# A change to a kernel

A Trainium2 kernel in raw Bass. Each change is traced through the code before it is run; then its result is given, and at the end why.

## The inputs

From the reference program:

~~~python
D_MODEL = 1024
BATCH = 1
SEQ = 256
DEPTH = 2
MEM_LEN = 256
D_FF = 2816
LN_EPS = 1e-5
RMS_EPS = 1e-6
ROPE_THETA = 10000.0
DEEPNORM_ALPHA = (2 * DEPTH) ** 0.25
DEEPNORM_BETA = (8 * DEPTH) ** -0.25
Q_BLOCK = 128
NEG_INF = -1e30
N_BRANCHES = 4
GMLP_CHUNK = 128
GMLP_GROUPS = 4
GMLP_WIDTH = 512
GMLP_GROUP_DIM = GMLP_WIDTH // GMLP_GROUPS
CONV_WIDTH = 512
CONV_K = 3
MLA_HEADS = 8
MLA_Q_RANK = 256
MLA_KV_RANK = 128
MLA_NOPE = 64
MLA_ROPE = 32
MLA_V = 64
NSA_HEADS = 8
NSA_KV_GROUPS = 2
NSA_HPG = NSA_HEADS // NSA_KV_GROUPS
NSA_DIM = 64
NSA_KV_WIDTH = NSA_KV_GROUPS * NSA_DIM
CMP_BLOCK = 32
CMP_STRIDE = 16
SLC_BLOCK = 64
SLC_TOPK = 8
WINDOW = 512
XATTN_HEADS = 4
XATTN_DIM = 128
IN_SPLITS = (GMLP_WIDTH, GMLP_WIDTH,
             CONV_WIDTH, CONV_WIDTH, CONV_WIDTH,
             MLA_Q_RANK, MLA_KV_RANK, MLA_ROPE,
             NSA_HEADS * NSA_DIM) + (NSA_KV_WIDTH,) * 6 + (NSA_HEADS * 3,) + (D_MODEL,) * N_BRANCHES
IN_WIDTH = sum(IN_SPLITS)
def setup_inputs(seed=0):
    out = dict(first_inputs(seed))
    for name, value in second_inputs(seed + 1).items():
        if name != "x":
            out[name + "_2"] = value
    return out
def setup_inputs(seed=0):
    import zlib
    import numpy as np
    out = dict(_drawn_inputs(seed))
    spreads = {}
    factors = {'b_in': 5.232,
     'gmlp_ln_g': 8.0,
     'gmlp_ln_b': 8.0,
     'gmlp_bs': 8.0,
     'mla_qnorm_g': 8.0,
     'mla_kvnorm_g': 8.0,
     'nsa_pe_k': 25.384,
     'nsa_pe_v': 8.0,
     'ple_norm_2': 14.339,
     'gla_gate_bias_2': 3.507,
     'gla_head_norm_2': 3.908,
     'lru_conv_b_2': 3.083,
     'lru_ba_2': 64.0,
     'lru_bx_2': 42.167,
     'hgrn_lb_logits_2': 8.0,
     'hgrn_head_norm_2': 2.842}
    for name, (base, spread) in spreads.items():
        noise = np.random.default_rng([zlib.crc32(name.encode()), seed]).standard_normal(out[name].shape)
        drawn = base * np.exp(spread * noise) if base else spread * noise
        out[name] = __import__('jax').numpy.asarray(drawn.astype(out[name].dtype))
    for name, factor in factors.items():
        out[name] = (out[name] * factor).astype(out[name].dtype)
    return out
~~~

## The kernel

This version passes the check below. Parts that the changes do not touch are left out, as marked.

~~~python
from contextlib import ExitStack
import numpy as np
import concourse.bass as bass
from concourse import mybir
P = 128
F32 = mybir.dt.float32
F32R = mybir.dt.float32r
BF16 = mybir.dt.bfloat16
ACT = mybir.ActivationFunctionType
ALU = mybir.AluOpType
AX = mybir.AxisListType
D = 1024
T = 256
DC = D // P
TT = T // P
FF = 2816
FC = FF // P
DEPTH = 2
ALPHA = float((2 * DEPTH) ** 0.25)
LN_EPS, RMS_EPS = 1e-5, 1e-6
# ... lines 21 to 23 left out
Z_U, Z_V, Z_CB, Z_CC, Z_CH, Z_N = 14, 18, 22, 26, 30, 34
Z_GATES = 4 * DC
# ... lines 26 to 31 left out
def count_blocks():
    ffn = 3 * FC
    first = (2 * ffn + Z_N + 3 + Z_GATES + 4 * 4 + DC
# ... lines 35 to 102 left out
    after = (p[None] > p[:, None]) * NEG
# ... lines 104 to 107 left out
class Tally:
    def __init__(self):
        self.n, self.it, self.per = {}, None, {}
    def value(self, key):
        v = self.n.get(key, 0)
        return v if self.it is None else self.it * self.per[key] + v
    def up(self, key, k=1):
        self.n[key] = self.n.get(key, 0) + k
        return self.value(key)
# ... lines 117 to 126 left out
def build_program(nc, stream, small, table, masks, mix_w, mix_b, wcmp, x_in, mem_in, p_in, out):
# ... lines 128 to 131 left out
    with ctx:
        def sb(name, shape, dt=F32):
            return ctx.enter_context(nc.sbuf_tensor(name, shape, dt))
        def sem(name):
# ... lines 136 to 139 left out
        X = sb("X", [P, DC, T])
        XH = sb("XH", [P, DC, T], F32R)
        XL = sb("XL", [P, DC, T], F32R)
        W8 = sb("W8", [P, DC, T])
        M = sb("M", [P, DC, T])
        Z = sb("Z", [P, Z_N, T])
        G = sb("G", [P, 2, DC, T])
        BH = sb("BH", [P, DC, T], F32R)
        BL = sb("BL", [P, DC, T], F32R)
# ... lines 149 to 159 left out
        S1 = sb("S1", [P, T])
        S2 = sb("S2", [P, 512])
        S3 = sb("S3", [P, 512])
        S4 = sb("S4", [P, 512])
# ... lines 164 to 175 left out
        Y = ctx.enter_context(nc.psum_tensor("Y", [P, 4, 512], F32))
# ... lines 177 to 179 left out
        chunk_ready = sem("chunk_ready")
        bank_taken = [sem(f"bank_taken{i}") for i in range(RING)]
        small_landed, x_landed, wcmp_landed = sem("small_landed"), sem("x_landed"), sem("wcmp_landed")
        mix_landed, in_landed = sem("mix_landed"), sem("in_landed")
        act_step, dve_step = sem("act_step"), sem("dve_step")
        dve_act, dve_pe, act_dve, act_pe = sem("dve_act"), sem("dve_pe"), sem("act_dve"), sem("act_pe")
        scores_ready, pt_ready, o_ready, o_taken, y_ready = (sem("scores_ready"), sem("pt_ready"), sem("o_ready"),
                                                             sem("o_taken"), sem("y_ready"))
        out_stored, pool_const = sem("out_stored"), sem("pool_const")
        def col(name, i=0, k=1):
            a = cols[name][0]
            return SM[:, a + i:a + i + k]
# ... lines 192 to 194 left out
        ONES, IDF = tab("ones"), tab("ident")
# ... lines 196 to 206 left out
        def nsa_unit(u):
# ... lines 208 to 210 left out
            return dict(q=Z[s, Z_Q + c, :], k=Z[s, k, :], v=lambda kt: VSW[:, 2 * br + kt, s], row=64 * g, width=64, c=c,
                        first=False, last=u % 4 == 3, opens=u % 4 == 0, gate=3 * (4 * g + c) + 1 + br, scale=0.125, full=False)
        def cross_unit(h):
            return dict(q=Z[:, 4 + h, :], k=Z[:, h, :], v=lambda kt: Z[:, 8 + 2 * kt:10 + 2 * kt, :].rearrange(
                "p a t -> p (a t)")[:, h * P:h * P + P], row=0, width=P, c=h, first=True, last=True, opens=True, gate=None,
                scale=P ** -0.5, full=True)
        block = ctx.enter_context(nc.Block())
        @block.sync
        def _(sp):
# ... lines 220 to 234 left out
        def _(pool):
            pool.memset(ZB[:, :], 0.0).then_inc(pool_const, 1)
            pool.memset(EPS[:, 0:1], LN_EPS).then_inc(pool_const, 1)
            pool.memset(EPS[:, 1:2], RMS_EPS).then_inc(pool_const, 1)
            pool.memset(EPS[:, 2:3], 1.0).then_inc(pool_const, 1)
            def low(j):
                r, s = j % RAW, j % SPLIT
                pool.tensor_tensor(wl[:, s, :], raw[:, r, :], wh[:, s, :].bitcast(F32), ALU.subtract).then_inc(lo_done, 1)
# ... lines 243 to 251 left out
        def _(pe):
            t = Tally()
            t.n.update(block=0, chunk=0)
            def claim():
                m = t.n["chunk"]
                t.up("chunk")
                b = m % RING
                if m >= RING:
                    pe.wait_ge(bank_taken[b], t.value(("round", b)))
                t.up(("round", b))
                return R[:, b, :]
# ... lines 263 to 266 left out
            def three(o, w, hi, lo, start, stop, begins=False, end=None):
# ... lines 268 to 272 left out
                if end is not None:
                    i.then_inc(end, 1)
            def dense(hi, lo, k_tiles=DC, ready=None):
                s = weights()
                for j in range(8 // k_tiles):
                    o = claim()
                    for k in range(k_tiles):
                        if ready is not None and j == 0:
                            ready(k)
                        a = (j * k_tiles + k) * P
                        three(o[:, 0:T], (slice(None), s, slice(a, a + P)), hi[:, k, :], lo[:, k, :], k == 0,
                              k == k_tiles - 1, begins=j == 0 and k == 0, end=chunk_ready if k == k_tiles - 1 else None)
            def tokens_major(hi, lo, per=2, tiles=DC):
                o = [claim(), claim()]
                for b in range(tiles // per):
                    s = weights()
                    for kk in range(per):
                        k = b * per + kk
                        for tt in range(TT):
                            last = k == tiles - 1
# ... lines 293 to 299 left out
                            if last:
                                i.then_inc(chunk_ready, 1)
            def from_dve(k=1):
                pe.wait_ge(dve_pe, t.up(dve_pe, k))
            def from_act(k=1):
                pe.wait_ge(act_pe, t.up(act_pe, k))
            def taken(m):
# ... lines 307 to 313 stand in the diff
                    dense(XH, XL, ready=ready)
                    dense(XH, XL)
                def down(f, end=None):
                    from_dve()
                    s = weights()
# ... lines 319 to 326 stand in the diff
                        up_pair()
                        down(j)
                    t.leave((FC - 2) // 4)
                up_pair()
                down(FC - 2)
                down(FC - 1, end=y_ready)
            def stats(n, wait):
                o = claim()
                for c in range(n[0]):
                    wait(c)
                    i = pe.matmul(o[:, 0:T], ONES, n[1](c), start=c == 0, stop=c == n[0] - 1, skip_group_check=True)
                i.then_inc(chunk_ready, 1)
            def norm(n, src, mean, wait=None):
# ... lines 340 to 345 stand in the diff
                    for tt in range(TT):
                        i = pe.matmul(S[:, tt * T:tt * T + T], a["q"][:, tt * P:tt * P + P], a["k"], start=True, stop=True,
                                      skip_group_check=True)
# ... lines 349 to 387 left out
            def mixer(l):
# ... lines 389 to 396 left out
                last = t.n["chunk"] - 1
                taken(last)
                for c in (Z_KS, Z_KW, Z_Q, Z_Q + 1, Z_Q + 2, Z_Q + 3):
                    pe.matmul(claim()[:, 0:T], tab("perm64"), Z[:, c, :], start=True, stop=True).then_inc(chunk_ready, 1)
# ... lines 401 to 403 left out
                i.then_inc(chunk_ready, 1)
# ... lines 405 to 409 left out
                i.then_inc(chunk_ready, 1)
# ... lines 411 to 421 left out
                for g in range(2):
# ... lines 423 to 425 left out
                    i.then_inc(chunk_ready, 1)
                from_dve()
                pe.matmul(claim()[:, 0:CMP], tab("perm64"), KC[:, 0, :], start=True, stop=True).then_inc(chunk_ready, 1)
                from_dve()
                pe.matmul(claim()[:, 0:P], tab("sel16", CMP), VCs[:, :], start=True, stop=True).then_inc(chunk_ready, 1)
                from_dve()
                for tt in range(TT):
                    for g in range(2):
# ... lines 434 to 439 left out
                        i.then_inc(chunk_ready, 1)
# ... lines 441 to 444 left out
                i.then_inc(chunk_ready, 1)
# ... lines 446 to 454 left out
                for tt in range(TT):
# ... lines 456 to 459 left out
                    pe.matmul(o, h, wl[sl], start=False, stop=True).then_inc(chunk_ready, 1)
                from_dve()
                pe.matmul(claim()[:, 0:T], tab("place", 64), S1[0:64, :], start=True, stop=True).then_inc(chunk_ready, 1)
                norm(4, lambda c: Z[:, Z_V + c, :], True, lambda c: None)
                from_dve(4)
                for tt in range(TT):
# ... lines 466 to 468 left out
                    i.then_inc(chunk_ready, 1)
                from_act(2)
                VT = W8[:, 4:8, :].rearrange("p (a b) t -> p a (b t)", a=2)
                for g in range(4):
                    o = claim()
                    a = g * P
                    for tt in range(TT):
                        c = slice(tt * P, tt * P + P)
                        pe.matmul(o[:, c], ONES[0:1, :], BSR[:, a:a + P], start=True, stop=False, skip_group_check=True)
                        i = pe.matmul(o[:, c], VT[:, tt, g * P:g * P + P], WS[:, g, :], start=False, stop=True,
                                      skip_group_check=True)
                    i.then_inc(chunk_ready, 1)
# ... lines 481 to 487 left out
                for u in range(0, 16, 4):
                    units[u]["before"] = lambda c=u // 4: pe.matmul(
                        Y[:, 3, 0:T], VCB[:, c, :], S4[:, 0:T], start=True, stop=False, skip_group_check=True)
                attention(units, lambda u: dense(XH, XL))
                for b in range(2):
# ... lines 493 to 516 stand in the diff
                    dense(XH, XL, ready=split_ready if j == 0 else None)
                taken(t.n["chunk"] - 1)
                gu = cols["gate_up"][0]
                for j in range(2):
                    pe.matmul(claim()[:, 0:T], SM[0:16, gu + j * P:gu + j * P + P], Z[0:16, c["lr"], :], start=True,
                              stop=True).then_inc(chunk_ready, 1)
# ... lines 523 to 528 left out
                i.then_inc(chunk_ready, 1)
# ... lines 530 to 532 left out
                for n in range(4):
# ... lines 534 to 538 left out
                    i.then_inc(chunk_ready, 1)
                from_dve()
                ST = Z[:, 30:34, :].rearrange("p n (c v) -> p n c v", c=2)
                for h in range(4):
# ... lines 543 to 546 left out
                    i.then_inc(chunk_ready, 1)
                for j in range(2):
                    o = claim()
                    from_act()
                    pe.matmul(o, ONES, W8[:, 2 * j:2 * j + 2, :].rearrange("p a t -> p (a t)"), start=True,
                              stop=True).then_inc(chunk_ready, 1)
                from_dve()
                s = weights()
                for j in range(8):
# ... lines 556 to 565 stand in the diff
                for _ in range(2):
                    tokens_major(XH, XL)
                KT = G[:, 0, :, :].rearrange("p (t c) k -> p t (c k)", t=2)
                V = G[:, 1, :, :].rearrange("p (t c) k -> p t (c k)", t=2)
                for tt in range(TT):
                    for b in range(2):
# ... lines 572 to 576 left out
                        i.then_inc(chunk_ready, 1)
                from_act()
                for n in range(4):
                    s = slice(64 * (n % 2), 64 * (n % 2) + 64)
                    for b in range(2):
                        o = claim()
                        for h in range(4):
                            k = slice((4 * b + h) * P, (4 * b + h) * P + P)
                            i = pe.matmul(o[:, h * P:h * P + P], KT[s, n // 2, k], V[s, n // 2, k], start=True, stop=True,
                                          skip_group_check=True)
                        i.then_inc(chunk_ready, 1)
# ... lines 588 to 592 left out
                    i.then_inc(y_ready, 1)
                for j in range(4):
                    o = claim()
                    from_act()
# ... lines 597 to 637 stand in the diff
            t = Tally()
            t.n.update(hi=0, chunk=0, begun=1)
            def split_next():
                n = t.n["hi"]
                if t.it is None and n >= NB:
                    return
                act.wait_ge(raw_landed[n % RAW], t.up(("raw", n % RAW), 16))
                if n >= SPLIT:
                    act.wait_ge(block_begun, t.up("begun"))
                t.up("hi")
                act.activation(wh[:, n % SPLIT, :], raw[:, n % RAW, :], ACT.Copy).then_inc(hi_done, 1)
            def step(i):
                i.then_inc(act_step, 1)
                act.wait_ge(act_step, t.up(act_step))
            def give_dve(i):
                i.then_inc(act_dve, 1)
                act.wait_ge(act_dve, t.up(act_dve))
            def give_pe(i):
                i.then_inc(act_pe, 1)
                act.wait_ge(act_pe, t.up(act_pe))
            def from_dve(k=1):
                act.wait_ge(dve_act, t.up(dve_act, k))
            def chunk():
                m = t.n["chunk"]
                act.wait_ge(chunk_ready, t.up("chunk"))
                t.up(("round", m % RING))
                return m, R[:, m % RING, :]
            def skip(k):
                for _ in range(k):
                    m = t.n["chunk"]
                    t.up("chunk")
                    t.up(("round", m % RING))
            def take(i, m, wait=True):
                i.then_inc(bank_taken[m % RING], 1)
                if wait:
                    act.wait_ge(bank_taken[m % RING], t.value(("round", m % RING)))
            def ffn():
                def hidden(j):
                    m, o = chunk()
                    give_dve(act.activation(EB[:, j % 2, :], o[:, 0:T], ACT.Tanh, scale=0.5))
                    skip(1)
                def pair(j):
                    split_next()
                    hidden(j)
                    split_next()
                pair(0)
                per = {"hi": BODY, "chunk": 8, "begun": BODY, act_dve: 4, **{("round", b): 2 for b in range(RING)},
                       **{("raw", r): 32 for r in range(RAW)}}
                with act.Fori(0, (FC - 2) // 4) as it:
                    t.enter(it, per)
                    for j in range(4):
                        pair(j + 1)
                        split_next()
                    t.leave((FC - 2) // 4)
# ... lines 692 to 697 stand in the diff
                give_dve(act.activation(S3[:, 0:width], S2[:, 0:width], ACT.Exp, scale=-0.5))
            def norm(n, src, mean, scale, eps, bias, hi):
                if mean:
                    skip(1)
                for c in range(n):
                    from_dve()
                    give_pe(act.activation(W8[:, c, :], src(c), ACT.Square))
                rstd(n, scale, eps)
                if hi is not None:
                    for c in range(n):
# ... lines 708 to 713 stand in the diff
                cuts = (0, 256, 512) if a["full"] else (0, 128, 384)
                for tt in range(TT):
                    i = act.activation(PR[:, b, cuts[tt]:cuts[tt + 1]], S[:, cuts[tt]:cuts[tt + 1]], ACT.Exp, scale=a["scale"],
                                       bias=nm[:, b, tt:tt + 1], accum_out=ls[:, b, tt:tt + 1])
# ... lines 718 to 729 left out
            def plain(dst, scale=1.0, wait=False):
                m, o = chunk()
                take(act.activation(dst, o[:, 0:T], ACT.Copy, scale=scale), m, wait)
            def mixer(l):
                def z(c):
                    split_next()
                    m, o = chunk()
                    take(act.activation(Z[:, c, :], o[:, 0:T], ACT.Identity, bias=col(f"b_in{l}", c)), m, wait=False)
# ... lines 738 to 770 left out
                for tt in range(TT):
                    m, o = chunk()
                    take(act.activation(VT[:, tt, :], o, ACT.Copy), m)
                    act.sem_inc(act_pe, 1)
                    t.up(act_pe)
                skip(4)
                def gate(b, c):
# ... lines 778 to 780 left out
                    take(act.activation(G[:, b % 2, c, :], o[:, 0:T], ACT.Tanh, scale=0.5, bias=NB_IN[:, j:j + 1]), m, wait=False)
# ... lines 782 to 786 left out
                attention([nsa_unit(u) for u in range(16)], lambda u: gate(2 + u // 8, u % 8))
                for _ in range(8):
                    split_next()
# ... lines 790 to 807 stand in the diff
                    take(act.activation(Z[:, 8 + 2 * tt:10 + 2 * tt, :].rearrange("p a t -> p (a t)"), o, ACT.Copy), m, wait=False)
                for c in range(4):
                    split_next()
                    m, o = chunk()
                    i = act.activation(Z[:, 4 + c, :], o[:, 0:T], ACT.Copy)
                    take(i, m)
# ... lines 814 to 822 stand in the diff
            def gla():
                c = mixer0_chunks()
                for j in range(c["n"]):
# ... lines 826 to 840 left out
                act.sem_inc(act_pe, 1)
# ... lines 842 to 860 left out
                act.sem_inc(act_dve, 1)
# ... lines 862 to 867 left out
                give_dve(act.activation(W8[:, 0:4, :], W8[:, 0:4, :], ACT.Exp, scale=0.5))
                from_dve()
                give_dve(act.activation(W8[:, 0:4, :], W8[:, 0:4, :], ACT.Tanh, scale=0.7978845608028654))
# ... lines 871 to 879 stand in the diff
                    plain(Z[:, j, :], 1.0 if 8 <= j < 16 else 0.5, wait=j == 23)
                act.sem_inc(act_dve, 1)
                t.up(act_dve)
# ... lines 883 to 900 left out
                act.sem_inc(act_pe, 1)
                t.up(act_pe)
                skip(8)
                act.wait_ge(y_ready, t.up(y_ready, 0) + 4)
# ... lines 905 to 908 left out
                for j in range(4):
                    rstd(1, 1.0 / 128, 1, 512)
                    from_dve()
# ... lines 912 to 920 stand in the diff
            give_pe(act.activation(CMSK[:, :, :].rearrange("p a b -> p (a b)"), Z[:, 1, P:T], ACT.Copy))
            act.wait_ge(pool_const, 4)
            for _ in range(SPLIT - 1):
                split_next()
            from_dve()
# ... lines 926 to 981 stand in the diff
            t.n.update(chunk=0)
            def step(i):
                i.then_inc(dve_step, 1)
                dve.wait_ge(dve_step, t.up(dve_step))
            def give_act(i):
                i.then_inc(dve_act, 1)
                dve.wait_ge(dve_act, t.up(dve_act))
            def give_pe(i):
                i.then_inc(dve_pe, 1)
                dve.wait_ge(dve_pe, t.up(dve_pe))
            def from_act(k=1):
                dve.wait_ge(act_dve, t.up(act_dve, k))
            def chunk():
                m = t.n["chunk"]
                dve.wait_ge(chunk_ready, t.up("chunk"))
                t.up(("round", m % RING))
                return m, R[:, m % RING, :]
            def skip(k):
                for _ in range(k):
                    m = t.n["chunk"]
                    t.up("chunk")
                    t.up(("round", m % RING))
            def take(i, m):
                i.then_inc(bank_taken[m % RING], 1)
                dve.wait_ge(bank_taken[m % RING], t.value(("round", m % RING)))
            def taken():
                m = t.n["chunk"] - 1
                dve.wait_ge(bank_taken[m % RING], t.value(("round", m % RING)))
            tt_, ts_, stt = dve.tensor_tensor, dve.tensor_scalar, dve.scalar_tensor_tensor
            def ffn(scale):
                def hidden(j):
                    b = j % 2
                    e, h = EB[:, b, :], HID[:, b, :]
                    from_act()
                    m, o = chunk()
                    take(stt(e, e, 1.0, o[:, 0:T], ALU.add, ALU.mult), m)
                    m, o = chunk()
                    take(stt(h, e, 0.5 * scale, o[:, 0:T], ALU.mult, ALU.mult), m)
                    step(dve.tensor_copy(HH[:, b, :], h))
                    give_pe(tt_(HL[:, b, :], h, HH[:, b, :].bitcast(F32), ALU.subtract))
                hidden(0)
                with dve.Fori(0, (FC - 2) // 4) as it:
                    t.enter(it, {"chunk": 8, dve_step: 4, dve_pe: 4, act_dve: 4, **{("round", b): 2 for b in range(RING)}})
                    for j in range(4):
                        hidden(j + 1)
                    t.leave((FC - 2) // 4)
# ... lines 1028 to 1053 stand in the diff
                    take(ts_(S1[:, :], o[:, 0:T], scale, None, ALU.mult), m)
                    for c in range(n):
                        give_act(tt_(src(c), src(c), S1[:, :], ALU.subtract))
                elif squares:
                    for c in range(n):
                        dve.sem_inc(dve_act, 1)
# ... lines 1060 to 1109 left out
            def mixer(l):
# ... lines 1111 to 1151 left out
                for tt in range(TT):
# ... lines 1153 to 1159 left out
                    dve.sem_inc(dve_act, 1)
# ... lines 1161 to 1168 left out
                dve.sem_inc(dve_pe, 1)
# ... lines 1170 to 1201 left out
                dve.sem_inc(dve_pe, 1)
                t.up(dve_pe)
                attention([mla_unit(h) for h in range(8)], lambda u: skip(2))
                dve.sem_inc(dve_pe, 1)
# ... lines 1206 to 1219 left out
                dve.sem_inc(dve_act, 1)
# ... lines 1221 to 1224 left out
                dve.sem_inc(dve_pe, 1)
                t.up(dve_pe)
                split(BH[:, 4:8, :], BL[:, 4:8, :], O[:, :, :])
                taken()
                merge(2)
                merge(3)
# ... lines 1231 to 1243 stand in the diff
                give_act(stt(e, x, -1.0, x, ALU.mult, ALU.max))
                step(ts_(x, x, 0.0, None, ALU.min))
                from_act()
                step(tt_(x, x, e, ALU.subtract))
            def gla():
# ... lines 1249 to 1273 left out
                dve.sem_inc(dve_pe, 1)
# ... lines 1275 to 1294 left out
                dve.sem_inc(dve_act, 1)
# ... lines 1296 to 1320 left out
                from_act()
                step(stt(w, w, 1.0, xg, ALU.add, ALU.mult))
                give_act(stt(Z[:, 18:22, :], Z[:, 26:30, :], 0.5, w, ALU.mult, ALU.mult))
# ... lines 1324 to 1330 stand in the diff
                skip(4)
                from_act()
                q, f = Z[:, 0:8, :], Z[:, 8:16, :]
# ... lines 1334 to 1349 left out
                for n in range(4):
# ... lines 1351 to 1362 left out
                    dve.sem_inc(dve_pe, 1)
# ... lines 1364 to 1369 left out
                from_act()
                g, o8 = Z[:, 16:24, :], Z[:, 24:32, :]
                step(stt(g, W8[:, :, :], 1.0, g, ALU.add, ALU.mult))
# ... lines 1373 to 1379 stand in the diff
            step(tt_(LB[:, 2, :], l0, l1, ALU.max))
            step(tt_(LB[:, 0, :], l1, LB[:, 2, :], ALU.subtract))
            give_act(tt_(LB[:, 1, :], l0, LB[:, 2, :], ALU.subtract))
# ... lines 1383 to 1385 left out
            step(tt_(LB[:, 0, :], LB[:, 0, :], LB[:, 2, :], ALU.mult))
            step(stt(LB[:, 1, :], LB[:, 1, :], 0.5, LB[:, 2, :], ALU.mult, ALU.mult))
            step(tt_(LB[:, 0, :], LB[:, 0, :], LB[:, 1, :], ALU.add))
# ... lines 1389 to 1440 stand in the diff
    run = lambda a, n: list(range(a, a + n))
    idx = []
    for a in (kc, vc, ks, vs, kw, vw):
# ... lines 1444 to 1570 left out
~~~

## The check

Each version is built for the chip and then run in the instruction-level simulator with its race detector on. The run must end, and the outputs must be finite and agree with the reference within bounds. A version can fail by a data race, a semaphore race, a deadlock, NaN or inf, wrong values, a read of memory that it has not written, or a refusal by the build. The simulator fills memory that was never written with NaN and refuses most reads of bytes that still belong to an earlier tile.

## Change 1, to the kernel above

~~~diff
--- before.py
+++ after.py
@@ -307,7 +307,7 @@
                 pe.wait_ge(bank_taken[m % RING], m // RING + 1)
             def split_ready(k):
                 from_dve()
-            def ffn(ready):
+            def ffn(ready, early=None):
                 for b in range(4):
                     pe.matmul(Y[:, b, :], ZB[:, 0:P], ZB[:, :], start=True, stop=False, skip_group_check=True)
                 def up_pair(ready=None):
@@ -319,8 +319,10 @@
                     for c in range(DC):
                         three(Y[:, c // 2, (c % 2) * T:(c % 2) * T + T], (slice(None), s, slice(c * P, c * P + P)),
                               HH[:, f % 2, :], HL[:, f % 2, :], False, False, begins=c == 0,
-                              end=end if c == DC - 1 else None)
+                              end=end if c % 2 == 1 else None)
                 up_pair(ready)
+                if early is not None:
+                    early()
                 with pe.Fori(0, (FC - 2) // 4) as it:
                     t.enter(it, {"block": BODY, "chunk": 8, dve_pe: 4, **{("round", b): 2 for b in range(RING)}})
                     for j in range(4):
@@ -340,6 +342,15 @@
                 if mean:
                     stats((n, src), wait)
                 stats((n, lambda c: W8[:, c, :]), lambda c: from_act())
+            def residual_norm(mean):
+                o = [(claim(), X)] if mean else []
+                o.append((claim(), W8))
+                for c in range(DC):
+                    from_act()
+                    for bank, src in o:
+                        i = pe.matmul(bank[:, 0:T], ONES, src[:, c, :], start=c == 0, stop=c == DC - 1, skip_group_check=True)
+                        if c == DC - 1:
+                            i.then_inc(chunk_ready, 1)
             def scores(u, a):
                 S = Y[:, u % 2, :]
                 if a["full"]:
@@ -493,24 +504,23 @@
                     from_dve()
                     for _ in range(4):
                         dense(BH[:, 4 * b:4 * b + 4, :], BL[:, 4 * b:4 * b + 4, :], k_tiles=4)
-                first = t.n["chunk"]
                 for c in range(DC):
                     dense(XH, XL, ready=split_ready if c == 0 else None)
-                return first
             def cross():
-                from_dve(DC + 1)
-                for _ in range(4):
+                from_dve()
+                for _ in range(2):
+                    dense(BH, BL)
+                residual_norm(True)
+                for _ in range(2):
                     dense(BH, BL)
                 tokens_major(BH, BL)
                 for c in range(4):
-                    dense(XH, XL)
+                    dense(XH, XL, ready=split_ready if c == 0 else None)
                 from_act()
                 attention([cross_unit(h) for h in range(4)], lambda u: None)
                 from_dve()
-                first = t.n["chunk"]
                 for _ in range(4):
                     dense(BH, BL, k_tiles=4)
-                return first
             def gla():
                 c = mixer0_chunks()
                 for j in range(c["n"]):
@@ -556,10 +566,8 @@
                     three(claim()[:, 0:T], (slice(None), s, slice(j * P, j * P + P)), BH[:, j % 4, :], BL[:, j % 4, :], True, True,
                           begins=j == 0, end=chunk_ready)
                 from_dve()
-                first = t.n["chunk"]
                 for _ in range(DC):
                     dense(BH, BL)
-                return first
             def hgrn():
                 for j in range(24):
                     dense(XH, XL, ready=split_ready if j == 0 else None)
@@ -597,41 +605,35 @@
                     pe.matmul(o, ONES, W8[:, 2 * j:2 * j + 2, :].rearrange("p a t -> p (a t)"), start=True,
                               stop=True).then_inc(chunk_ready, 1)
                 from_dve()
-                first = t.n["chunk"]
                 for _ in range(DC):
                     dense(BH, BL)
-                return first
             pe.wait_ge(small_landed, 48)
             pe.wait_ge(pool_const, 4)
             from_act()
-            xs = lambda c: X[:, c, :]
             first_split = lambda k: from_dve() if k == 0 else None
             ffn(first_split)
             for l in range(DEPTH):
-                norm(DC, xs, True, lambda c: from_dve())
-                first = mixer(l)
-                norm(DC, xs, True, lambda c, f=first: taken(f + c))
-                first = cross()
-                norm(DC, xs, True, lambda c, f=first: taken(f + c))
+                residual_norm(True)
+                mixer(l)
+                cross()
+                residual_norm(True)
                 ffn(split_ready)
-                norm(DC, xs, True, lambda c: from_dve())
+                residual_norm(True)
                 if l + 1 < DEPTH:
                     ffn(split_ready)
-            from_dve(DC)
             for l in range(DEPTH):
-                norm(DC, None, False)
+                residual_norm(False)
                 ffn(split_ready)
-                norm(DC, None, False)
+                residual_norm(False)
                 gla() if l == 0 else hgrn()
-                norm(DC, None, False)
-                ffn(split_ready)
-                norm(DC, None, False)
-                from_dve(DC + 1)
+                residual_norm(False)
+                ffn(split_ready, early=from_dve)
                 for _ in range(2):
-                    dense(BH, BL, k_tiles=2)
+                    dense(BH[:, 4:6, :], BL[:, 4:6, :], k_tiles=2)
+                residual_norm(False)
                 for c in range(DC):
-                    dense(XH, XL)
-            norm(DC, None, False)
+                    dense(XH, XL, ready=split_ready if c == 0 else None)
+            residual_norm(False)
             assert t.n["block"] == NB, (t.n["block"], NB)
         @block.scalar
         def _(act):
@@ -692,6 +694,7 @@
                 pair(FC - 1)
                 split_next()
                 split_next()
+                t.up(y_ready, 4)
             def rstd(n, scale, eps, width=T):
                 m, o = chunk()
                 step(act.activation(S2[:, 0:width], o[:, 0:width], ACT.Ln, scale=scale, bias=EPS[:, eps:eps + 1]))
@@ -708,6 +711,27 @@
                         from_dve()
                         b = 0.0 if bias is None else bias(c)
                         give_dve(act.activation(hi[:, c, :], W8[:, c, :], ACT.Identity, bias=b))
+            def square(c):
+                from_dve()
+                act.activation(W8[:, c, :], X[:, c, :], ACT.Square).then_inc(act_pe, 1)
+                t.up(act_pe)
+            def residual_norm(mean, bias=None, hi=XH, beside=None):
+                skip(2 if mean else 1)
+                from_dve()
+                step(act.activation(S3[:, 0:T], S2[:, 0:T], ACT.Ln))
+                give_dve(act.activation(S3[:, 0:T], S3[:, 0:T], ACT.Exp, scale=-0.5))
+                if hi is None:
+                    return
+                for c in range(DC):
+                    from_dve()
+                    b = 0.0 if bias is None else bias(c)
+                    act.activation(hi[:, c, :], W8[:, c, :], ACT.Identity, bias=b).then_inc(act_dve, 1)
+                    t.up(act_dve)
+                    if beside is not None:
+                        beside(c)
+            def squares():
+                for c in range(DC):
+                    square(c)
             def softmax(u, a):
                 from_dve()
                 S, b = Y[:, u % 2, :], u % 2
@@ -790,18 +814,26 @@
                 skip(16)
                 for c in range(DC):
                     from_dve()
+                    if c == 0:
+                        act.dma_start(G[:, 0, :, :], mem_in).then_inc(in_landed, 16)
                     give_dve(act.activation(XH[:, c, :], M[:, c, :], ACT.Copy, scale=0.5))
-                act.dma_start(G[:, 0, :, :], mem_in).then_inc(in_landed, 16)
-                for _ in range(DC):
-                    split_next()
-                skip(DC)
-            def cross():
+                split_next()
+                split_next()
                 from_dve()
                 give_dve(act.activation(BH[:, :, :], G[:, 0, :, :], ACT.Copy))
-                for c in range(4):
+                for c in range(DC):
+                    if c >= 2:
+                        split_next()
+                    skip(1)
+                    square(c)
+            def cross(bias):
+                for c in range(2):
                     split_next()
                     plain(Z[:, c, :])
-                for _ in range(4):
+                residual_norm(True, bias, beside=lambda c: split_next() if c in (1, 3, 5) else None)
+                for c in range(2, 4):
+                    plain(Z[:, c, :])
+                for _ in range(3):
                     split_next()
                 for tt in range(TT):
                     m, o = chunk()
@@ -814,9 +846,11 @@
                 act.sem_inc(act_pe, 1)
                 t.up(act_pe)
                 attention([cross_unit(h) for h in range(4)], lambda u: None)
-                for _ in range(4):
+                for k in range(4):
                     split_next()
-                skip(DC)
+                    skip(2)
+                    square(2 * k)
+                    square(2 * k + 1)
             def logsig_parts(e, n):
                 step(act.activation(e, e, ACT.Exp, scale=-1.0))
                 give_dve(act.activation(e, e, ACT.Ln, bias=EPS[:, 2:3]))
@@ -871,9 +905,10 @@
                 from_dve()
                 step(act.activation(BH[:, 0:4, :], O[:, :, :], ACT.Copy))
                 give_dve(act.activation(BH[:, 4:8, :], Z[:, 18:22, :], ACT.Copy))
-                for _ in range(DC):
+                for c in range(DC):
                     split_next()
-                skip(DC)
+                    skip(1)
+                    square(c)
             def hgrn():
                 for j in range(24):
                     split_next()
@@ -912,9 +947,10 @@
                 give_dve(act.activation(W8[:, :, :], Z[:, 16:24, :], ACT.Tanh))
                 from_dve()
                 give_dve(act.activation(BH[:, :, :], Z[:, 24:32, :], ACT.Copy))
-                for _ in range(DC):
+                for c in range(DC):
                     split_next()
-                skip(DC)
+                    skip(1)
+                    square(c)
             act.wait_ge(small_landed, 48)
             step(act.activation(CAUS[:, :], Z[:, 0:2, :].rearrange("p a t -> p (a t)")[:, 0:3 * P], ACT.Copy))
             step(act.activation(IDB[:, :], IDF, ACT.Copy))
@@ -926,56 +962,54 @@
             give_dve(act.activation(LB[:, 0:2, :], LB[:, 0:2, :], ACT.Exp))
             act.wait_ge(x_landed, 16)
             give_dve(act.activation(XH[:, :, :], X[:, :, :], ACT.Copy))
-            xs = lambda c: X[:, c, :]
             ffn()
-            t.up(y_ready)
             for l in range(DEPTH):
-                ln = lambda i: norm(DC, xs, True, 1.0 / D, 0, lambda c: col(f"ln{i}_b{l}", c), XH)
-                ln(1)
+                bias = lambda i: lambda c: col(f"ln{i}_b{l}", c)
+                squares()
+                residual_norm(True, bias(1))
                 act.dma_start(WC[:, :, :], wcmp[l]).then_inc(wcmp_landed, 16)
                 act.dma_start(WS[:, :, :], mix_w[l]).then_inc(mix_landed, 16)
                 act.dma_start(BSR, mix_b[l]).then_inc(mix_landed, 16)
                 mixer(l)
-                ln(2)
-                cross()
-                ln(3)
+                cross(bias(2))
+                residual_norm(True, bias(3))
                 ffn()
-                t.up(y_ready)
-                if l + 1 < DEPTH:
-                    ln(4)
-                else:
-                    norm(DC, xs, True, 1.0 / D, 0, None, None)
+                squares()
+                residual_norm(True, bias(4), XH if l + 1 < DEPTH else None)
                 if l + 1 < DEPTH:
                     ffn()
-                    t.up(y_ready)
+            squares()
             for l in range(DEPTH):
-                rms = lambda: norm(DC, xs, False, 1.0 / D, 1, None, XH)
-                rms()
+                residual_norm(False)
                 ffn()
-                t.up(y_ready)
-                rms()
+                squares()
+                residual_norm(False)
                 gla() if l == 0 else hgrn()
-                rms()
                 act.dma_start(G[:, 0, 0:2, :], p_in[l]).then_inc(in_landed, 16)
+                residual_norm(False)
+                from_dve()
+                give_dve(act.activation(BH[:, 4:6, :], G[:, 0, 0:2, :], ACT.Copy))
                 ffn()
-                t.up(y_ready)
-                rms()
-                from_dve()
-                give_dve(act.activation(BH[:, 0:2, :], G[:, 0, 0:2, :], ACT.Copy))
-                for j in range(2):
-                    split_next()
-                    for i in range(4):
-                        plain(M[:, 4 * j + i, :], wait=True)
+                split_next()
+                for i in range(4):
+                    plain(M[:, i, :], wait=True)
+                squares()
+                split_next()
+                for i in range(4, 8):
+                    plain(M[:, i, :], wait=True)
+                residual_norm(False)
                 for c in range(DC):
                     split_next()
                     m, o = chunk()
                     take(act.activation(W8[:, c, :], o[:, 0:T], ACT.Tanh, scale=0.5), m)
                     act.sem_inc(act_dve, 1)
                     t.up(act_dve)
-            norm(DC, xs, False, 1.0 / D, 1, None, None)
-            from_dve()
-            act.dma_start(out, X[:, :, :]).then_inc(out_stored, 16)
-            act.wait_ge(out_stored, 16)
+                squares()
+            residual_norm(False, hi=None)
+            for c in range(0, DC, 2):
+                from_dve(2)
+                act.dma_start(out[:, c:c + 2, :], X[:, c:c + 2, :]).then_inc(out_stored, 16)
+            act.wait_ge(out_stored, 16 * (DC // 2))
         @block.vector
         def _(dve):
             t = Tally()
@@ -1028,26 +1062,72 @@
                 hidden(FC - 1)
             def ybank(c):
                 return Y[:, c // 2, (c % 2) * T:(c % 2) * T + T]
-            def add_y(alpha, give):
-                dve.wait_ge(y_ready, t.up(y_ready))
+            def tell(sem, i):
+                i.then_inc(sem, 1)
+                t.up(sem)
+            def add_y(alpha):
                 for c in range(DC):
-                    give(stt(X[:, c, :], X[:, c, :], alpha, ybank(c), ALU.mult, ALU.add))
-            def add_chunks(alpha, signal_act=False):
+                    if c % 2 == 0:
+                        dve.wait_ge(y_ready, t.up(y_ready))
+                    tell(dve_act, stt(X[:, c, :], X[:, c, :], alpha, ybank(c), ALU.mult, ALU.add))
+            def add_chunks(alpha):
                 for c in range(DC):
                     m, o = chunk()
                     take(stt(X[:, c, :], X[:, c, :], alpha, o[:, 0:T], ALU.mult, ALU.add), m)
-                    if signal_act:
-                        dve.sem_inc(dve_act, 1)
-                        t.up(dve_act)
+                    dve.sem_inc(dve_act, 1)
+                    t.up(dve_act)
+            def residual_norm(mean, gain, bias=None, last=False):
+                v, w, y = S2[:, 0:T], S4[:, T:T + T], S3[:, 0:T]
+                if mean:
+                    m, o = chunk()
+                    take(ts_(S1[:, :], o[:, 0:T], 1.0 / D, None, ALU.mult), m)
+                    step(tt_(w, S1[:, :], S1[:, :], ALU.mult))
+                    m, o = chunk()
+                    take(stt(v, o[:, 0:T], 1.0 / D, w, ALU.mult, ALU.subtract), m)
+                    give_act(ts_(v, v, 0.0, LN_EPS, ALU.max, ALU.add))
+                    for c in range(DC):
+                        i = tt_(X[:, c, :], X[:, c, :], S1[:, :], ALU.subtract)
+                        step(i) if c == DC - 1 else tell(dve_step, i)
+                    from_act()
+                else:
+                    m, o = chunk()
+                    take(ts_(v, o[:, 0:T], 1.0 / D, RMS_EPS, ALU.mult, ALU.add), m)
+                    dve.sem_inc(dve_act, 1)
+                    t.up(dve_act)
+                    from_act()
+                step(tt_(w, y, y, ALU.mult))
+                step(stt(w, w, -0.5, v, ALU.mult, ALU.mult))
+                step(stt(y, w, 1.5, y, ALU.add, ALU.mult))
+                if last:
+                    for c in range(DC):
+                        if not mean:
+                            tell(dve_act, stt(X[:, c, :], X[:, c, :], gain(c), y, ALU.mult, ALU.mult))
+                            continue
+                        step(stt(W8[:, c, :], X[:, c, :], gain(c), y, ALU.mult, ALU.mult))
+                        tell(dve_act, ts_(X[:, c, :], W8[:, c, :], bias(c), None, ALU.add))
+                    return
+                ahead = 2
+                for c in range(DC + ahead):
+                    if c < DC:
+                        tell(dve_act, stt(W8[:, c, :], X[:, c, :], gain(c), y, ALU.mult, ALU.mult))
+                    if c >= ahead:
+                        k = c - ahead
+                        from_act()
+                        tell(dve_pe, stt(XL[:, k, :], W8[:, k, :], bias(k) if mean else 0.0, XH[:, k, :].bitcast(F32), ALU.add,
+                                         ALU.subtract))
+                if mean:
+                    for c in range(DC):
+                        i = ts_(X[:, c, :], W8[:, c, :], bias(c), None, ALU.add)
+                        step(i) if c == DC - 1 else tell(dve_step, i)
+                dve.wait_ge(dve_pe, t.value(dve_pe))
             def sharpen(scale, eps, width=T):
                 from_act()
                 m, o = chunk()
                 y, v, w = S3[:, 0:width], S2[:, 0:width], S4[:, 0:width] if width > T else S4[:, T:T + width]
                 take(ts_(v, o[:, 0:width], scale, eps, ALU.mult, ALU.add), m)
                 step(tt_(w, y, y, ALU.mult))
-                step(tt_(w, w, v, ALU.mult))
-                step(ts_(w, w, -0.5, 1.5, ALU.mult, ALU.add))
-                step(tt_(y, y, w, ALU.mult))
+                step(stt(w, w, -0.5, v, ALU.mult, ALU.mult))
+                step(stt(y, w, 1.5, y, ALU.add, ALU.mult))
             def norm(n, src, mean, scale, eps, gain, bias, hi, lo, squares=False, dst=None):
                 if mean:
                     m, o = chunk()
@@ -1231,13 +1311,16 @@
                 for c in range(DC):
                     from_act()
                     give_pe(stt(XL[:, c, :], M[:, c, :], 0.5, XH[:, c, :].bitcast(F32), ALU.mult, ALU.subtract))
-            def cross():
                 dve.wait_ge(in_landed, t.up(in_landed, 16))
                 dve.sem_inc(dve_act, 1)
                 t.up(dve_act)
                 from_act()
                 give_pe(tt_(BL[:, :, :], G[:, 0, :, :], BH[:, :, :].bitcast(F32), ALU.subtract))
-                skip(10)
+                add_chunks(ALPHA)
+            def cross(gain, bias):
+                skip(2)
+                residual_norm(True, gain, bias)
+                skip(8)
                 attention([cross_unit(h) for h in range(4)], lambda u: None)
                 split(BH[:, 0:4, :], BL[:, 0:4, :], O[:, :, :])
             def logsig(x, e, big):
@@ -1324,7 +1407,7 @@
                 from_act()
                 step(tt_(BL[:, 0:4, :], O[:, :, :], BH[:, 0:4, :].bitcast(F32), ALU.subtract))
                 give_pe(tt_(BL[:, 4:8, :], Z[:, 18:22, :], BH[:, 4:8, :].bitcast(F32), ALU.subtract))
-                add_chunks(1.0, signal_act=True)
+                add_chunks(1.0)
             def hgrn():
                 skip(24)
                 from_act()
@@ -1373,7 +1456,7 @@
                 give_act(tt_(o8, o8, g, ALU.mult))
                 from_act()
                 give_pe(tt_(BL[:, :, :], o8, BH[:, :, :].bitcast(F32), ALU.subtract))
-                add_chunks(1.0, signal_act=True)
+                add_chunks(1.0)
             dve.wait_ge(x_landed, 16)
             dve.wait_ge(small_landed, 48)
             l0, l1 = col("lb0", 0, DC), col("lb1", 0, DC)
@@ -1389,52 +1472,44 @@
             step(ts_(LB[:, 2, :], LB[:, 1, :], -1.0, None, ALU.mult))
             from_act()
             give_pe(tt_(XL[:, :, :], X[:, :, :], XH[:, :, :].bitcast(F32), ALU.subtract))
-            xs = lambda c: X[:, c, :]
             ffn(0.5)
             for l in range(DEPTH):
-                ln = lambda i: norm(DC, xs, True, 1.0 / D, LN_EPS, lambda c: col(f"ln{i}_g{l}", c),
-                                    lambda c: col(f"ln{i}_b{l}", c), XH, XL)
-                add_y(ALPHA, give_pe)
-                ln(1)
+                gain = lambda i: lambda c: col(f"ln{i}_g{l}", c)
+                bias = lambda i: lambda c: col(f"ln{i}_b{l}", c)
+                add_y(ALPHA)
+                residual_norm(True, gain(1), bias(1))
                 mixer(l)
+                cross(gain(2), bias(2))
                 add_chunks(ALPHA)
-                ln(2)
-                cross()
-                add_chunks(ALPHA)
-                ln(3)
+                residual_norm(True, gain(3), bias(3))
                 ffn(0.5)
-                add_y(ALPHA, give_pe)
-                if l + 1 < DEPTH:
-                    ln(4)
-                else:
-                    norm(DC, xs, True, 1.0 / D, LN_EPS, lambda c: col(f"ln4_g{l}", c), lambda c: col(f"ln4_b{l}", c), None, None)
+                add_y(ALPHA)
+                residual_norm(True, gain(4), bias(4), last=l + 1 == DEPTH)
                 if l + 1 < DEPTH:
                     ffn(0.5)
             for l in range(DEPTH):
-                def rms(gain, squares=False):
-                    norm(DC, xs, False, 1.0 / D, RMS_EPS, lambda c: col(gain, c), None, XH, XL, squares=squares)
-                rms(f"ffn_g{l}_0", squares=l == 0)
+                rms = lambda name: residual_norm(False, lambda c: col(name, c))
+                rms(f"ffn_g{l}_0")
                 ffn(0.5)
-                add_y(1.0, give_act)
+                add_y(1.0)
                 rms(f"mix_g{l}")
                 gla() if l == 0 else hgrn()
                 rms(f"ffn_g{l}_1")
-                ffn(0.5)
-                add_y(1.0, give_act)
-                rms(f"ple_g{l}")
                 dve.wait_ge(in_landed, t.up(in_landed, 16))
                 dve.sem_inc(dve_act, 1)
                 t.up(dve_act)
                 from_act()
-                give_pe(tt_(BL[:, 0:2, :], G[:, 0, 0:2, :], BH[:, 0:2, :].bitcast(F32), ALU.subtract))
+                give_pe(tt_(BL[:, 4:6, :], G[:, 0, 0:2, :], BH[:, 4:6, :].bitcast(F32), ALU.subtract))
+                ffn(0.5)
+                add_y(1.0)
                 skip(8)
+                rms(f"ple_g{l}")
                 for c in range(DC):
                     skip(1)
                     from_act()
                     step(stt(M[:, c, :], W8[:, c, :], 1.0, M[:, c, :], ALU.add, ALU.mult))
                     give_act(stt(X[:, c, :], M[:, c, :], 0.5, X[:, c, :], ALU.mult, ALU.add))
-            norm(DC, xs, False, 1.0 / D, RMS_EPS, lambda c: col("final_g", c), None, None, None)
-            dve.sem_inc(dve_act, 1)
+            residual_norm(False, lambda c: col("final_g", c), last=True)
 def in_columns():
     at = np.cumsum([0, 512, 512, 512, 512, 512, 256, 128, 32, 512] + [128] * 6 + [24] + [D] * 4)
     u, v, cb, cc, ch, ql, kvl, kr, q, kc, vc, ks, vs, kw, vw, gt, ga = at[:17]
~~~

### Trace

1. Hunks in order.
- PE `ffn(ready, early)`: `y_ready` now rises once per Y bank (c = 1, 3, 5, 7); `early()` runs after the first `up_pair`.
- PE `residual_norm`: claims one or two R banks, reads X and W8, one `from_act()` per c.
- PE `mixer`, `cross`, `gla`, `hgrn`: `first` goes. `cross` puts the norm after two key blocks and gates Q with `split_ready`.
- PE driver: the ple blocks use `BH[:, 4:6]` ahead of the norm.
- ACT: `t.up(y_ready, 4)` in `ffn`; `square`, `residual_norm`, `squares`; `mem_in` issued at c == 0; `split_next` moved; `p_in` earlier; output in four DMAs.
- DVE: `tell`, per-bank `add_y`, `residual_norm` on S1–S4, reworked `sharpen`, BL[4:6] before the ple ffn, `skip` counts moved.

2. Y handover. `end=end if c % 2 == 1 else None` gives 4 increments per ffn, and `add_y` waits once at even c. At c = 0 the count means c = 1 is finished, so all of bank 0 is complete, since the Trainium skill says matmuls complete in program order. DVE then reads bank 0 while PE writes banks 1 to 3, which are different banks and no collision. The next `ffn` zeroes Y only after PE has passed eight `from_act()`, each behind a square that waited for its add. ACT's tally rises 4 per ffn, so hgrn's `t.up(y_ready, 0) + 4` has the right base. DVE's tally inside hgrn is left out; PE's hgrn part still produces four increments, unchanged.

3. Squares and stats. `square(c)` waits `from_dve()`, reads X[c], writes W8[c], and raises `act_pe`. PE reads X[c] and W8[c] after that count, so X is ordered through DVE, ACT, PE. The two accumulation groups sit in two claimed banks, so their start flags do not clear each other. The X bank signals first at c = 7, then the W8 bank. Could DVE change X while PE still reads it? The subtraction follows the second `chunk()`, raised by the final matmul. Closed.

4. DVE statistics. v = E[x²] − mean², clamped at 0 with LN_EPS added; ACT takes Ln and Exp(−0.5·). Newton: w = y², w = −0.5·w·v, y = (w + 1.5)·y, the same form as before. RMS adds its eps in the same operation as the scale. Every dependent step waits through `step`, `take` or `give_act`. The fp32 variance loses digits only if the mean dwarfs the spread, and nothing printed suggests that for the residual. The clamp and eps keep Ln finite.

5. Pipelined loop. At c = 0 and 1 only W8[0] and W8[1] are told. At c = 2 W8[2] is told, then `from_act()` for XH[0], then XL[0]. At c = 8 and 9 only XL[6] and XL[7] remain. XL[k] reads an unwaited W8[k]: is that a same-engine hazard? ACT read W8[k] after its dve_act count and raised act_dve afterwards, so the wait orders it. PE's `split_ready` sees XL[k], hence XH[k] too. The later X write reads W8 and ends in a `step` for all eight. The last mean branch steps W8 before the X write.

6. Mixed increments on one semaphore. `dve.sem_inc(dve_act, 1)` in the RMS branch follows a `take` wait on a later DVE operation, and its chunk already implies all earlier adds were seen. After `rms(f"ffn_g{l}_1")`, the final `dve.wait_ge(dve_pe, ...)` implies every dve_act tell was consumed. In `add_chunks` the `take` wait precedes `sem_inc`. ACT's pending act_dve increments are consumed by DVE before the PE chunks that any later `sem_inc` follows. No ambiguous count.

7. Mixer tail. ACT from_dve counts: 8 for M, 1 for the landed memory, 8 squares. DVE gives merge's 8 (its body is left out), `sem_inc` 1, and `add_chunks` 8. Does the early `mem_in` DMA overwrite a live gate? It writes G[:, 0]; gate 2 is in slot 0 (`b % 2`), gate 3 in slot 1, and `merge(2)` comes before `merge(3)` on DVE. The first awaited M value belongs to the final merge, since the following XL loop consumes XH made from it. The merge body being unseen leaves a small doubt, but no contrary line.
Two `split_next` calls wait for output blocks 0 and 1 to begin; PE starts them from XL and needs no later ACT work. BH is rewritten only after `from_dve()` for the landing, when the branch products are merged. From c = 2, each `split_next` waits for block c to begin, while DVE drains earlier banks independently.

8. Ring size and cross. The Fori steps chunk 8 and each round 2, so RING is 4. Chunks in order: K0, K1 (ACT), mean, square (DVE), K2, K3 (ACT), two value banks, four Q. DVE accounts skip(2) + 2 + skip(8) = 12; ACT 2 + 2 + 2 + 2 + 4 = 12.
Suspected deadlock: `beside` calls `split_next` at c = 1, 3, 5 before ACT takes K2 and K3. Those wait for the K2, K3 and first value block to begin. K2 reuses K0's bank, K3 reuses K1's, both taken; the value pair reuses the norm banks, taken by DVE before the W8 loop. All three begin. With RING 4 no cycle exists. Splits total 2 + 3 + 3 + 4 = 12, matching 4 K, 4 value and 4 Q blocks. PE takes 1 dve_pe for BL and 8 at Q, in DVE's order.
The output loop takes two chunks per block, and each pair of squares needs only the block already split. DVE's adds never wait on ACT there.

9. Ple. PE takes eight `split_ready`, then `early` = `from_dve`, then the hidden counts; DVE gives 8 XL, BL, hidden. BH[4:6] is rewritten after gla or hgrn products were added, so PE no longer reads it. The p_in DMA is issued after `squares`, at which point earlier G users have completed through the added chunks.
After ffn: four ple chunks are taken, then `squares` needs only `add_y`, then four more. PE's norm claim waits for the fifth ple chunk's bank, which ACT takes after squares. No cycle. DVE `skip(8)` precedes the norm chunk, as on PE. M writes use `wait=True` and precede act_dve counts that DVE awaits.

10. Ends. After the last ln4 the eight X tells meet `squares()`, and PE has eight `from_act()`. The final pass gives 1 + 8 dve_act against `from_dve()` and four `from_dve(2)`. Each DMA slices `out[:, c:c + 2, :]` against an equal X slice; the old whole copy was X's three-axis shape. The wait of 64 is the sum of all four, so it does not rely on partial counts. Block order and count per phase are unchanged, so the `NB` assert holds: 8 mixer, 12 + 4 cross, 8 gla or hgrn, 2 + 8 ple.

11. Weighing. No printed line shows a broken count, a ring cycle or an unordered overlap. The riskiest new access is the early G write at c == 0, closed by `from_dve()` behind merge(3)'s first product, with the merge body unseen. Next is cross's interleaved splits, closed by DVE taking both norm banks before ACT's XH loop. The forecast is a pass.

Verdict before the run: it passes the check (chance of passing: 84 in 100).

### Result

The version passed the check.

## Why change 1 passed

A near version failed with a data race:

~~~text
PsumBankConflict: PSUM bank conflict (core 0): PE WRITE(Y) and the earlier Activation READ(Y) both use PSUM bank 0, partitions 0-31, and nothing orders them: the earlier instruction is Activation instruction #1684 and engine PE is only synchronized with Activation instructions through #1682.
Prior Instruction I-17082 : ACT Activation wait:S[act_step]>=99 out=[dt.float32@W8_set:[[2048, 128], [1, 512]]] in=[dt.float32@Y_set:[[2048, 128], [1, 512]], 0, 1, 0] func=ActivationFunctionType.Square  update:S[act_pe]++1
[cut]
~~~

From that version to this one:

~~~diff
--- before.py
+++ after.py
@@ -695,4 +695,5 @@
                 split_next()
                 split_next()
+                t.up(y_ready, 4)
             def rstd(n, scale, eps, width=T):
                 m, o = chunk()
~~~

The near version broke at the count on `y_ready`. The change makes PE raise it four times per ffn (`end=end if c % 2 == 1 else None`) and deletes ACT's separate `t.up(y_ready)` calls. ACT consults that tally only in hgrn among the printed lines: `act.wait_ge(y_ready, t.up(y_ready, 0) + 4)`. Seven ffns precede hgrn, so 28 increments are already there and the wait must ask for 32. `t.up(y_ready, 4)` in ACT's `ffn` gives that base.

Without that line the printed tally stays at 0 and the wait asks for 4, reached after the first ffn. ACT may then read Y before hgrn's matmuls have written it. The message fits: a `Square` into W8, 512 wide, reads Y bank 0, and a PE write to the same bank is unordered with it. The line of that access is left out, but the one line that differs changes only ACT's tally, and the only printed wait that uses this tally is hgrn's. Before the change, one `t.up(y_ready)` per ffn matched one increment.

The rule comes from the code, a wait threshold must include every earlier increment, and from the Trainium skill's PSUM page, that two engines on one bank and quadrant must be ordered by semaphore.

The trace in hindsight. The forecast was right. Step 2 decided it: "ACT's tally rises 4 per ffn", which gives hgrn's wait its base; this is the line the near version lacks. Step 2's account of DVE's tally inside hgrn rests on lines that are left out, as does step 7's reading of merge. Step 4's remark on the residual's mean is a judgement without data. The pass settles those doubts for the simulator run and its inputs; a chip was not run. Step 11 ranks the early G write as riskiest, while the near version broke at the `y_ready` count, which step 2 had already closed.

To carry over. When a change alters how often a semaphore rises per phase, recompute the tally on every engine that later waits on it, including an engine that skips the phase's own waits and uses the count only much later.
